# A change to a kernel

A Trainium2 kernel in Tile. Each change is traced through the code before it is run; then its result is given, and at the end why.

## The inputs

From the reference program:

~~~python
D_MODEL = 1024
BATCH = 1
SEQ = 1024
DEPTH = 1
HG_EXPAND = 128
HG_HEADS = D_MODEL // HG_EXPAND
HG_DK = HG_EXPAND
HG_DV = D_MODEL // HG_HEADS
HG_QK = HG_HEADS * HG_DK
HG_WIDTH = HG_HEADS * HG_DV
HG_CHUNK = 64
RET_HEADS = D_MODEL // 256
RET_DK = D_MODEL // RET_HEADS
RET_DV = 2 * RET_DK
RET_QK = RET_HEADS * RET_DK
RET_WIDTH = RET_HEADS * RET_DV
RET_CHUNK = 128
ROPE_BASE = 10000.0
D_FF = 4 * D_MODEL
DEEPNORM_ALPHA = (2 * DEPTH) ** 0.25
DEEPNORM_BETA = (8 * DEPTH) ** -0.25
LN_EPS = 1e-5
HEAD_NORM_EPS = 1e-6
ADA_SCALE = 0.1
IN_SIZES = (HG_QK, HG_QK, HG_WIDTH, HG_WIDTH,
            RET_QK, RET_QK, RET_WIDTH, RET_WIDTH,
            D_MODEL, D_MODEL)
IN_WIDTH = sum(IN_SIZES)
kernel_name = "hgrn2_retention_gated_hybrid_deepnorm_adaln"
_drawn_inputs = setup_inputs
def setup_inputs(seed: int = 0) -> dict:
    key = jax.random.key(seed)
    ks = jax.random.split(key, 20)
    f32 = jnp.float32
    def nrm(k, shape, scale):
        return jax.random.normal(k, shape, f32) * scale
    x = nrm(ks[0], (BATCH, SEQ, D_MODEL), 1.0)
    c = nrm(ks[1], (BATCH, D_MODEL), 1.0)
    positions = jnp.broadcast_to(jnp.arange(SEQ, dtype=jnp.int32), (BATCH, SEQ))
    lb_logits = nrm(ks[2], (DEPTH, HG_QK), 0.5)
    w_ada = nrm(ks[3], (DEPTH, D_MODEL, 6 * D_MODEL), ADA_SCALE * D_MODEL ** -0.5)
    b_ada = nrm(ks[4], (DEPTH, 6 * D_MODEL), 0.01)
    w_in = nrm(ks[5], (DEPTH, D_MODEL, IN_WIDTH), D_MODEL ** -0.5)
    w_pa = nrm(ks[6], (DEPTH, HG_WIDTH, D_MODEL), HG_WIDTH ** -0.5)
    w_pb = nrm(ks[7], (DEPTH, RET_WIDTH, D_MODEL), RET_WIDTH ** -0.5)
    w_o = nrm(ks[8], (DEPTH, D_MODEL, D_MODEL), DEEPNORM_BETA * D_MODEL ** -0.5)
    ln1_g = 1.0 + nrm(ks[9], (DEPTH, D_MODEL), 0.02)
    ln1_b = nrm(ks[10], (DEPTH, D_MODEL), 0.02)
    w_up = nrm(ks[11], (DEPTH, D_MODEL, D_FF), D_MODEL ** -0.5)
    b_up = nrm(ks[12], (DEPTH, D_FF), 0.02)
    w_down = nrm(ks[13], (DEPTH, D_FF, D_MODEL), DEEPNORM_BETA * D_FF ** -0.5)
    b_down = nrm(ks[14], (DEPTH, D_MODEL), 0.02)
    ln2_g = 1.0 + nrm(ks[15], (DEPTH, D_MODEL), 0.02)
    ln2_b = nrm(ks[16], (DEPTH, D_MODEL), 0.02)
    return {"x": x, "c": c, "positions": positions, "lb_logits": lb_logits,
            "w_ada": w_ada, "b_ada": b_ada, "w_in": w_in, "w_pa": w_pa, "w_pb": w_pb,
            "w_o": w_o, "ln1_g": ln1_g, "ln1_b": ln1_b, "w_up": w_up, "b_up": b_up,
            "w_down": w_down, "b_down": b_down, "ln2_g": ln2_g, "ln2_b": ln2_b}
def setup_inputs(seed=0):
    import zlib
    import numpy as np
    out = dict(_drawn_inputs(seed))
    spreads = {}
    factors = {'b_ada': 4.632,
     'ln1_g': 2.721,
     'ln1_b': 2.771,
     'b_up': 4.681,
     'b_down': 18.06,
     'ln2_g': 8.215,
     'ln2_b': 8.181}
    for name, (base, spread) in spreads.items():
        noise = np.random.default_rng([zlib.crc32(name.encode()), seed]).standard_normal(out[name].shape)
        drawn = base * np.exp(spread * noise) if base else spread * noise
        out[name] = __import__('jax').numpy.asarray(drawn.astype(out[name].dtype))
    for name, factor in factors.items():
        out[name] = (out[name] * factor).astype(out[name].dtype)
    return out
~~~

## The kernel

This version passes the check below. Parts that the changes do not touch are left out, as marked.

~~~python
import math
from contextlib import ExitStack
from itertools import chain
import numpy as np
import concourse.bass as bass
import concourse.tile as tile
from concourse import mybir
F32 = mybir.dt.float32
F32R = mybir.dt.float32r
I32 = mybir.dt.int32
U8 = mybir.dt.uint8
AF = mybir.ActivationFunctionType
# ... lines 13 to 15 left out
P = 128
# ... lines 17 to 65 left out
        half, quad = j // s % 4, j // (4 * s) == r // (2 * s)
# ... lines 67 to 70 left out
def weave(a, b, na, nb):
    da = db = False
    ia = ib = 0
    while not (da and db):
        if not da and (db or ia * nb <= ib * na):
            ia += 1
            da = next(a, a) is a
        elif not db:
            ib += 1
            db = next(b, b) is b
def drain(g):
    for _ in g:
        pass
# ... lines 84 to 87 left out
    def tile(self, shape, dtype=F32, **kw):
        n, size = math.prod(shape[1:]), 1 if dtype == U8 else 4
        full = -(-n * size // LINE) * LINE // size
        if full == n:
            return self.pool.tile(list(shape), dtype, **kw)
        t = self.pool.tile([shape[0], full], dtype, **kw)[:, :n]
        return t if len(shape) == 2 else t.rearrange("p (a b) -> p a b", a=shape[1])
class Trunk:
    def __init__(self, ctx, tc, ins, out):
        self.ctx, self.tc, self.nc, self.i, self.out = ctx, tc, tc.nc, ins, out
# ... lines 98 to 102 left out
    def tick(self, flush=False):
        for p in self.pend:
            p[0] -= 1
        while True:
            due = next((p for p in self.pend if flush or p[0] <= 0), None)
            if due is None:
                return
            self.pend.remove(due)
            due[1]()
    def uid(self, s):
        self.n += 1
        return f"{s}_{self.n}"
    def pool(self, name, side=None, stack=None, **kw):
        p = (stack or self.ctx).enter_context(self.tc.tile_pool(name=name, bufs=1, side=side, **kw))
        return p if kw else Pool(p)
    def ps(self, tag, shape=(P, 512)):
        bufs = {"d": 3, "a": 2, "b": 1, "c": 2}[tag]
        t = self.psum.tile([P, 512], F32, tag="ps_" + tag, bufs=bufs, name=self.uid("ps" + tag))
        return t[:shape[0], :shape[1]]
    def ut(self, dt=F32R, k=4):
        t = self.up.tile([P, 2048], dt, tag="U", bufs=N_LARGE, name=self.uid("U"))
        return t.rearrange("p (k t) -> p k t", k=k)
# ... lines 125 to 133 stand in the diff
        mm(out, wh, ul, start=False, stop=False, skip_group_check=more)
        return r, mm(out, wl, uh, start=False, stop=stop, skip_group_check=more)
    def pieces(self, w, r0, c0):
        return [w[r0 + 512 * i:r0 + 512 * i + 512, c0:c0 + 256].rearrange("(k p) c -> p k c", p=P) for i in (0, 1)]
    def spec_T(self, w, r0, c0, key, place=("w", "w")):
        tiles = []
        for t in (0, 1):
            ops = []
            for i in (0, 1):
                src = (lambda a, t=t: a[:, :, t * P:(t + 1) * P])
                ops.append(((lambda d, i=i: d.rearrange("p (k c) -> p k c", k=8)[:, 4 * i:4 * i + 4, :]), i, src))
            tiles.append((key + (t,), place[t], ops))
        return self.pieces(w, r0, c0), tiles
    def spec_N(self, w, r0, c0, key):
        tiles = [(key + (i,), "w", [((lambda d: d.rearrange("p (k c) -> p k c", k=4)), i, (lambda a: a))]) for i in (0, 1)]
        return self.pieces(w, r0, c0), tiles
# ... lines 150 to 155 left out
    def specs_S(self, groups):
        V = self.nc.vector
        out, blocks = [], []
        for w, c0, key, inter in groups:
# ... lines 160 to 166 left out
            blocks.append({
# ... lines 168 to 171 left out
                "S2": lambda r, blk=blk, both=both, st=st: both("S2", st["S1"], blk(r[0], 0), ALU.subtract),
                "S3": lambda r, blk=blk, both=both: both("S3", blk(r[0], 0), blk(r[0], 1), ALU.subtract),
                "S4": lambda r, blk=blk, both=both, st=st: both("S4", blk(r[1], 0), st["S2"], ALU.subtract)})
        for g, (w, c0, key, inter) in enumerate(groups):
# ... lines 176 to 183 left out
            out.append(("next", (nk + ("A12",), "s", blocks[g + 1]["A12"])))
            out.append(("here", tail[0]))
        return out
    def specs_N7(self, w, c0, key):
        V = self.nc.vector
        out, kept = [], {}
        pc = lambda i, q, c: w[512 * i + 256 * q:512 * i + 256 * q + 256, c0 + 512 * c:c0 + 512 * c + 512].rearrange("(k p) c -> p k c", p=P)
        def pair(a, b, op, to=None):
# ... lines 192 to 194 left out
        def s1(kk):
            def f(r):
                kept[kk] = pair(r[0][:, kk % 2], r[1][:, kk % 2], ALU.add)
                return kept[kk]
            return f
        makes = (("A12", ((1, 0),), lambda kk: lambda r: r[0][:, kk % 2]),
                 ("A11", ((0, 0),), lambda kk: lambda r: r[0][:, kk % 2]),
                 ("S1", ((0, 1), (1, 1)), s1),
                 ("S2", ((0, 0),), lambda kk: lambda r: pair(kept[kk], r[0][:, kk % 2], ALU.subtract, kept[kk])),
                 ("S4", ((1, 0),), lambda kk: lambda r: pair(r[0][:, kk % 2], kept[kk], ALU.subtract)),
                 ("S3", ((0, 0), (0, 1)), lambda kk: lambda r: pair(r[0][:, kk % 2], r[1][:, kk % 2], ALU.subtract)),
# ... lines 206 to 211 left out
    def build_stream(self, phases, early):
# ... lines 213 to 215 left out
        for phase, specs in enumerate(phases):
            base = 0
            for pcs, tiles in specs:
                if pcs in ("next", "here"):
                    b = base + (2 if pcs == "next" else 0)
# ... lines 221 to 247 left out
    def _split_to(self, n):
        while self.w_split < min(n, len(self.w_tiles)):
# ... lines 250 to 258 left out
            if place == "s":
                hi = self.sp.tile([P, 512], F32R, tag="bh", bufs=6, name=self.uid("bh"))
                lo = self.sp.tile([P, 512], F32R, tag="bl", bufs=6, name=self.uid("bl"))
                src = ops(raws)
                if len(src.shape) == 3:
                    hi, lo = (a.rearrange("p (k c) -> p k c", k=4) for a in (hi, lo))
                self.split(hi, lo, src)
                self.w_done[self.w_split] = (hi, lo)
                self.w_split += 1
                continue
            if place == "U":
                t = self.ut(k=2)
                hi, lo = t[:, 0], t[:, 1]
            else:
                hi = self.wp.tile([P, 1024], F32R, tag="wh", bufs=3, name=self.uid("wh"))
                lo = self.wp.tile([P, 1024], F32R, tag="wl", bufs=3, name=self.uid("wl"))
            for d, i, s in ops:
                self.split(d(hi), d(lo), s(raws[i]))
            self.w_done[self.w_split] = (hi, lo)
            self.w_split += 1
    def W(self, key, k=8, ahead=2):
# ... lines 280 to 286 left out
        hi, lo = r
        v = (lambda x: x.rearrange("p (k c) -> p k c", k=k))
        return v(hi), v(lo)
    def dense_T(self, wh, wl, half, rhs=None, tag="d"):
# ... lines 291 to 296 left out
    def pieces_T(self, wh, wl, half):
        pd = self.ps("d")
        for k in range(KT):
            uh, ul = self.ublk(k, half)
            self.mm3(pd, wh[:, k], wl[:, k], uh, ul, k == 0, k == KT - 1)
            if k in (1, 3, 5):
                yield
        return pd
    def combine(self, name, f):
        hi, lo = self.ut(), self.ut()
        self.cb[name] = (hi, lo)
        for j in (0, 2):
            self.split(hi[:, j:j + 2], lo[:, j:j + 2], f[:, j:j + 2])
            yield
    def combos(self, Bf, tiles):
        V = self.nc.vector
        def sub(out, a, b):
            for j in (0, 2):
                V.tensor_tensor(out[:, j:j + 2], a[:, j:j + 2], b[:, j:j + 2], op=ALU.subtract)
        t1 = Bf["B11"]
        sub(t1, Bf["B12"], t1)
        yield
        yield from self.combine("T1", t1)
        yield "T1"
# ... lines 321 to 324 left out
        yield
        yield from self.combine("T2", t2)
        yield from self.combine("T3", t3)
        t4 = tiles()
        for j in range(4):
            V.tensor_tensor(t4[j], Bf["B21"][:, j], t2[:, j], op=ALU.subtract)
        self.cb["T4"] = hi, lo = self.ut(), self.ut()
        for j in range(4):
            self.split(hi[:, j], lo[:, j], t4[j])
            if j % 2:
                yield
    def product(self, pd, key, name, cb, first):
        wh, wl = self.W(key + (name,), ahead=4)
        uh, ul = self.cb[cb]
        for k in range(4):
            self.mm3(pd, wh[:, k], wl[:, k], uh[:, k], ul[:, k], first and k == 0, k == 3, more=not first)
    def et(self):
        return self.ev.tile([P, 512], F32, tag="e", bufs=self.e_bufs, name=self.uid("e"))
    def keep(self, src):
        t = self.et()
        self.nc.scalar.activation(t, src, AF.Copy)
        return t
    def seven(self, groups):
        V = self.nc.vector
        Z = self.ps("c")
        self.product(Z, groups[0][0], "A12", "B21", True)
# ... lines 351 to 357 stand in the diff
            x1 = self.keep(X)
            put(0, 0, Z, x1)
            Y = self.ps("a")
            self.product(Y, key, "S1", "T1", True)
            x3 = self.keep(Y)
            yield
            self.product(X, key, "S2", "T2", False)
            x2 = self.keep(X)
            self.product(Y, key, "S4", "B22", False)
            put(0, 1, Y, x2)
            yield
            last = g + 1 == len(groups)
            if last:
                Z = self.ps("c")
                self.product(Z, key, "A22", "T4", True)
                z = self.keep(Z)
# ... lines 374 to 382 left out
            yield
    def natural(self, key, put):
        V = self.nc.vector
        Y, X = [self.ps(c) for c in "aacc"], [self.ps(c) for c in "dddb"]
        z, x2, p5 = [], [], []
        def add(bank, kept, t, c):
            V.tensor_tensor(kept, bank, kept, op=ALU.add)
            put(t, c, kept)
        for name, cb, banks, first in (("A12", "B21", Y, True), ("A11", "B11", X, True), ("S1", "T1", Y, True),
# ... lines 392 to 394 left out
            for kk in range(4):
# ... lines 396 to 399 left out
                yield
            for t in range(4):
                if name == "A12":
                    z.append(self.keep(Y[t]))
                elif name == "A11":
                    add(X[t], z[t], t, 0)
                elif name == "S1":
                    p5.append(self.keep(Y[t]))
                elif name == "S2":
                    x2.append(self.keep(X[t]))
                elif name == "S4":
                    add(Y[t], x2[t], 4 + t, 0)
                elif name == "S3":
# ... lines 413 to 419 left out
    def consts(self):
# ... lines 421 to 432 left out
        self.ident = self.cst[:, K_ID:K_ID + P]
# ... lines 434 to 440 left out
        nc.tensor.transpose(pc, crow, self.ident[:8, :8])
# ... lines 442 to 449 left out
    def columns(self):
        nc, cp = self.nc, self.cp
        pc = self.ps("c", (P, P))
        nc.tensor.transpose(pc, self.rows, self.ident)
        nc.vector.tensor_copy(self.cols, pc)
    def forget_bound(self):
# ... lines 456 to 459 left out
        nc.vector.tensor_tensor(e, l, l, op=ALU.subtract)
# ... lines 461 to 464 left out
        nc.vector.tensor_tensor(self.lb, e, e, op=ALU.subtract)
# ... lines 466 to 479 left out
    def start(self):
# ... lines 481 to 492 left out
        for gi, (k0, nk) in enumerate(groups):
# ... lines 494 to 508 left out
            elif gi == 2:
# ... lines 510 to 530 left out
        def turn(k, hf):
            gi, kk = where[k]
            xg = loads[gi][0]
            pt = self.ps("c")
            for t in range(4):
                nc.tensor.transpose(pt[:, t * P:(t + 1) * P], xg[4 * hf + t][:, kk * P:(kk + 1) * P], self.ident)
            u = Bf[blocks[2 * (k // 4) + hf]][:, k % 4]
            nc.scalar.activation(u, pt, AF.Identity,
# ... lines 539 to 541 left out
            self.split(uh, ul, u)
# ... lines 543 to 550 left out
        for k in range(KT):
# ... lines 552 to 563 left out
            if k >= 4 and k < 7:
                next(combos)
# ... lines 566 to 572 left out
    def start_end(self, banks, combos):
# ... lines 574 to 584 left out
        drain(combos)
    def use_gate(self, dst, silu):
        def use(m, half, src, bank):
# ... lines 588 to 594 left out
    def use_turned(self, dst):
        kept = {}
        def use(m, half, src, bank):
            if m == 0:
                kept[half] = src
# ... lines 600 to 602 left out
            pe, po = kept[half], src
# ... lines 604 to 608 left out
            V.tensor_tensor(t[0], t[0], t[2], op=ALU.subtract)
# ... lines 610 to 614 left out
    def reload(self):
        t = self.ut(F32)
        self.nc.sync.dma_start(t.rearrange("p k t -> p (k t)"), self.b12_d)
        yield from self.combine("B12", t)
    def h_dense(self, h):
# ... lines 620 to 623 left out
        yield from self.h_cols(p, "hq", hd)
        yield from self.h_cols(p, "hf", hd)
    def h_cols(self, p, what, hd):
# ... lines 627 to 632 left out
        elif what == "hf":
            s["f"] = self.hp.tile([P, T], F32, tag="f", bufs=2, name=self.uid("f"))
            s["k"] = self.hp.tile([P, T], F32, tag="k", bufs=2, name=self.uid("k"))
        for hf in (0, 1):
            sl = slice(hf * 512, hf * 512 + 512)
            pd = yield from self.pieces_T(wh, wl, hf)
            if what == "hf":
# ... lines 640 to 643 left out
                nc.scalar.activation(s["k"][:, sl], s["k"][:, sl], AF.Copy, scale=self.omlb[:, h:h + 1])
# ... lines 645 to 649 left out
            yield
# ... lines 651 to 655 left out
    def h_rec(self, p, hd):
# ... lines 657 to 661 left out
        V = nc.vector
        fv = f.rearrange("p (b two) -> p two b", two=2)
        V.tensor_tensor(q[:, 2], q[:, 1], fv[:, 1], op=ALU.mult)
        yield
# ... lines 666 to 670 left out
        for bk in range(4):
            pa = ps[bk].rearrange("p (c w b) -> p c w b", c=2, w=3)
            for c in (0, 1):
                n = 2 * bk + c
                r = nc.tensor.matmul(pa[:, c], k[:, n * P:(n + 1) * P], q[:, :, n * 64:(n + 1) * 64], start=True, stop=True)
                if n == 0:
                    self.tc.keep_in_program_order(r)
# ... lines 678 to 692 left out
        for ln, sz in enumerate(H_SIZES):
# ... lines 694 to 704 left out
            yield
            ps = banks()
            for bk in range(4):
                for c in (0, 1):
# ... lines 709 to 712 left out
                    if n == 0:
                        self.tc.keep_in_program_order(r)
# ... lines 715 to 726 left out
            yield
# ... lines 728 to 735 left out
        yield
        kt, g = [], []
        for hf, tag in ((0, "b"), (1, "a")):
            pb = self.ps(tag)
            for c in range(4):
                cs = slice(hf * 512 + c * P, hf * 512 + c * P + P)
                r = nc.tensor.transpose(pb[:, c * P:(c + 1) * P], k[:, cs], self.ident)
                if c == 0:
                    self.tc.keep_in_program_order(r)
            kt.append(self.hp.tile([P, 512], F32, tag="kt", bufs=2, name=self.uid("kt")))
            nc.scalar.activation(kt[hf], pb, AF.Copy)
            g.append(self.hp.tile([P, 512], F32, tag="g", bufs=3, name=self.uid("g")))
            nc.sync.dma_start(g[hf], self.hg_d[h][:, hf * 512:hf * 512 + 512])
        yield
        vn = lambda n: v[:, n, hd * P:(hd + 1) * P]
        states = [None]
        for hf, tag in ((0, "a"), (1, "c")):
            pu = self.ps(tag)
            for c in range(4 - hf):
                r = nc.tensor.matmul(pu[:, c * P:(c + 1) * P], kt[hf][:, c * P:(c + 1) * P], vn(4 * hf + c), start=True, stop=True)
                if c == 0:
                    self.tc.keep_in_program_order(r)
# ... lines 758 to 766 left out
            yield
        for hf, tag in ((0, "c"), (1, "a")):
            po = self.ps(tag)
            prev = None
            for c in range(4):
# ... lines 772 to 775 left out
                else:
                    self.tc.keep_in_program_order(r)
# ... lines 778 to 781 left out
            nc.scalar.activation(ob, po.rearrange("p (c e) -> p c e", c=4), AF.Copy)
            sq = self.hp.tile([P, 512], F32, tag="ot", bufs=2, name=self.uid("sq")).rearrange("p (c e) -> p c e", c=4)
# ... lines 784 to 787 left out
            self.later(2, lambda ob=ob, rs=rs: [nc.scalar.activation(ob[:, c], ob[:, c], AF.Copy, scale=rs[:, c:c + 1]) for c in range(4)])
            self.later(H_DEFER, lambda ob=ob, hf=hf: self.h_out(h, hf, ob, g[hf]))
            yield
# ... lines 791 to 795 left out
    def h_out(self, h, hf, ob, g):
        nc = self.nc
        pb = self.ps("b")
        for c in range(4):
            r = nc.tensor.transpose(pb[:, c * P:(c + 1) * P], ob[:, c, :], self.ident)
            if c == 0:
                self.tc.keep_in_program_order(r)
        ot = self.hp.tile([P, 512], F32, tag="ot", bufs=2, name=self.uid("ot"))
        nc.vector.tensor_tensor(ot, pb, g, op=ALU.mult)
        nc.gpsimd.dma_start(self.oh_d[h][:, hf * 512:hf * 512 + 512], ot)
    def h_head_rec(self, h):
        for _ in self.h_rec(h // 2, h % 2):
            self.tick()
            yield
        while h == HH - 1 and self.pend:
            self.tick()
            yield
    def gate_proj(self, what, dst, ms):
        nc = self.nc
        for m in ms:
            wh, wl = self.W((what, m // 2, m % 2))
            for hf in (0, 1):
                pd = yield from self.pieces_T(wh, wl, hf)
                sg = self.wp.tile([P, 512], F32, tag="gate", bufs=2, name=self.uid("gate"))
                nc.scalar.activation(sg, pd, AF.Sigmoid)
                nc.gpsimd.dma_start(dst[m][:, hf * 512:hf * 512 + 512], sg)
                yield
    def h_merge(self):
        nc = self.nc
        o = []
        for e in range(KT):
# ... lines 827 to 834 stand in the diff
            for hf in (0, 1):
                sl = slice(hf * 512, hf * 512 + 512)
                sg = self.wp.tile([P, 512], F32, tag="gate", bufs=2, name=self.uid("sga"))
                nc.sync.dma_start(sg, self.ga_d[m][:, sl])
                pd = self.dense_T(wh, wl, hf, rhs)
                nc.vector.tensor_tensor(sg, pd, sg, op=ALU.mult)
                nc.gpsimd.dma_start(self.y1_d[m][:, sl], sg)
                yield
    def rotary(self):
        nc = self.nc
        V = nc.vector
        MAG = 12582912.0
        TWO_PI = 2.0 * math.pi
        def parts(v, bits):
            out = []
            for b in bits:
                if b is None:
# ... lines 852 to 868 left out
        pin = self.tc.keep_in_program_order
        for s in range(T // W):
# ... lines 871 to 874 left out
            pin(V.tensor_copy(a, pi))
# ... lines 876 to 880 left out
            yield
            for c in q16[:2]:
                pin(V.tensor_scalar(y, m, sgn * c, None, op0=ALU.mult))
                reduce(y, n)
                V.tensor_tensor(a, a, y, op=ALU.add)
                yield
            pin(V.scalar_tensor_tensor(a, m, sgn * q16[2], a, op0=ALU.mult, op1=ALU.add))
# ... lines 888 to 893 left out
            yield
    def rt(self, tag, shape, bufs, dt=F32):
        pool = self.ra if tag in ("ot", "rg", "stat") else self.rp
        return pool.tile(list(shape), dt, tag="r_" + tag, bufs=bufs, name=self.uid(tag))
# ... lines 898 to 901 left out
    def r_qk(self, h):
# ... lines 903 to 907 left out
        for hf in (0, 1):
            for n in (2 * hf, 2 * hf + 1):
                pb = self.ps("a")
                for c in (0, 1):
                    for e in (0, 1):
                        cc = 2 * n + c
                        nc.tensor.transpose(pb[:, c * 256 + e * P:c * 256 + (e + 1) * P], k[:, e, cc * P:(cc + 1) * P], self.ident)
                self.split(nh[:, n], nl[:, n], pb)
                st["kn"].append(tuple(a[:, n].rearrange("p (c d) -> p c d", c=2) for a in (nh, nl)))
            self.r_scores(h, hf, q, k)
            yield
    def r_scores(self, h, hf, q, k):
# ... lines 920 to 929 left out
        sf = self.rt("t", (P, 4, P), 2)
        nc.vector.tensor_tensor(sf, pa.rearrange("p (c i) -> p c i", c=4),
                                self.cst[:, K_CAUSAL:K_CAUSAL + P].unsqueeze(1).to_broadcast([P, 4, P]), op=ALU.mult)
        sh, sl = self.rt("sh", (P, 4, P), 2, F32R), self.rt("sl", (P, 4, P), 2, F32R)
        self.split(sh, sl, sf)
        self.rst[h]["s"].append((sh, sl))
    def behind(self, a, b):
        self.tc.add_manual_dep(a.ins, b.ins.name, mybir.DependencyInfo(mybir.DependencyClass.NoSync, mybir.DependencyReason.DATA),
                               reason="accumulation groups of one bank in turn")
    def r_v(self, h, n):
        nc = self.nc
        v = self.rt("v", (P, 512), 3)
        nc.sync.dma_start(v, self.rv_d[n * P:(n + 1) * P, 512 * h:512 * h + 512])
        hi, lo = self.rt("vh", (P, 512), 2, F32R), self.rt("vl", (P, 512), 2, F32R)
        sc = self.cst[:, K_VSC + h * 8 + n:K_VSC + h * 8 + n + 1]
        nc.scalar.activation(hi, v, AF.Copy, scale=sc)
        nc.vector.scalar_tensor_tensor(lo, v, sc, hi.bitcast(F32), op0=ALU.mult, op1=ALU.subtract)
        return hi, lo
    def r_head(self, h):
        nc, V = self.nc, self.nc.vector
# ... lines 950 to 954 left out
        yield from self.r_qk(h)
# ... lines 956 to 958 left out
        for n in range(8):
# ... lines 960 to 965 left out
            if n < 7:
# ... lines 967 to 969 left out
                for e in (0, 1):
# ... lines 971 to 973 left out
                    ns.append(self.rt("g", (P, 512), 4))
                    nc.scalar.activation(ns[e], G[e], AF.Copy)
# ... lines 976 to 982 left out
            nc.scalar.activation(of, po, AF.Copy, scale=self.cst[:, K_OSC + h * 8 + n:K_OSC + h * 8 + n + 1])
            self.r_norm(h, n, of)
            self.tick()
            yield
    def r_norm(self, h, n, of):
        nc, V = self.nc, self.nc.vector
        stat = self.rt("stat", (P, 16), 4)
        b6, mv, rs = stat[:, 0:6], stat[:, 8:10], stat[:, 12:13]
        V.bn_stats(b6, of)
        V.bn_aggr(mv, b6)
        V.tensor_scalar(rs, mv[:, 1:2], HEAD_EPS, None, op0=ALU.add)
        nc.gpsimd.tensor_tensor(rs, rs, self.mhalf[:, :1], op=ALU.pow)
        self.later(2, lambda: V.tensor_scalar(of, of, mv[:, 0:1], rs, op0=ALU.subtract, op1=ALU.mult))
        rg = self.rt("rg", (P, 4, P), 2)
        nc.sync.dma_start(rg, self.rg_d[h].rearrange("(e p) t -> p e t", p=P)[:, :, n * P:(n + 1) * P])
        self.later(4, lambda: self.r_out(h, n, of, rg))
    def r_out(self, h, n, of, rg):
        nc = self.nc
# ... lines 1001 to 1007 stand in the diff
        ap = self.aw
        parts = [(s, g, q) for s, g in ADA_ORDER for q in range(4)]
        loaded = {}
        def load(n):
            s, g, q = parts[n]
            c0 = s * D + 256 * g
            t = loaded[n] = ap.tile([P, 2, 256], F32, tag="adw", bufs=2, name=self.uid("adw"))
            self.nc.sync.dma_start(t, self.i["w_ada"][256 * q:256 * q + 256, c0:c0 + 256].rearrange("(k p) c -> p k c", p=P))
        load(0)
        load(1)
        yield
        ends = None
        for n, (s, g, q) in enumerate(parts):
            if q == 0:
                acc = ap.tile([P, 256], F32, tag="adacc", bufs=2, name=self.uid("acc"))
            w = loaded.pop(n)
            for j in (0, 1):
                r = self.ada_step(acc, w[:, j], 2 * q + j, q + j == 0)
                if j == 0:
                    self.tc.keep_in_program_order(r)
# ... lines 1028 to 1033 left out
            yield
# ... lines 1035 to 1058 left out
        self.nc.vector.tensor_tensor(ya, src, gb, op=ALU.mult)
        self.nc.gpsimd.tensor_tensor(ya, ya, y1, op=ALU.add)
    def merge_seven(self):
        nc, V = self.nc, self.nc.vector
        ADD, SUB = ALU.add, ALU.subtract
# ... lines 1064 to 1076 left out
        def prepare(n):
            s, jj, p = seq[n]
            left, right = stages[s][p][:2]
            if p == 0:
                raws[jj] = self.W(("pb", s, jj), ahead=2)
            r = raws[jj]
            tmp = lambda: self.mp.tile([P, 2, 512], F32, tag="s1", bufs=2, name=self.uid("s1"))
            if left == "S1":
                src = s1[jj] = tmp()
                V.tensor_tensor(src, r[0], r[1], op=ADD)
            elif left == "S2":
                if jj % 2 == 0:
                    S2.append(self.ut(F32))
                src = s2(jj)
                V.tensor_tensor(src, s1[jj], r[2], op=SUB)
            elif left == "S4":
                src = s2(jj)
                V.tensor_tensor(src, r[0], src, op=SUB)
            elif left == "S3":
                src = tmp()
                V.tensor_tensor(src, r[1], r[2], op=SUB)
            else:
                src = r[0]
            wh, wl = (self.wp.tile([P, 2, 512], F32R, tag=t, bufs=3, name=self.uid(t)) for t in ("wh", "wl"))
            self.split(wh, wl, src)
            u = self.mp.tile([P, 4, 512], F32R, tag="mv", bufs=3, name=self.uid("mv"))
            src = B({"T1": "B11", "T2": "B11", "T3": "B12", "T4": "B21"}.get(right, right), jj)
            self.split(u[:, 0:2], u[:, 2:4], src)
            if right == "B11":
                V.tensor_tensor(src, B("B12", jj), src, op=SUB)
            elif right == "B21":
                V.tensor_tensor(B("B12", jj), B("B22", jj), B("B12", jj), op=SUB)
            elif right == "T1":
                V.tensor_tensor(src, B("B22", jj), src, op=SUB)
            elif right == "T2" and jj < 2:
                V.tensor_tensor(B("B21", jj), B("B21", jj), src, op=SUB)
            elif right == "T3" and jj < 2:
                V.tensor_tensor(B("B21", jj + 2), B("B21", jj + 2), B("B11", jj + 2), op=SUB)
            parts[n] = wh, wl, u
        def multiply(n):
            s, jj, p = seq[n]
            bank, first = stages[s][p][2:]
            if bank not in banks:
                banks[bank] = [self.ps(c) for c in {"X": "dddb", "Y": "aacc"}[bank]]
            elif first and jj == 0:
                banks[bank] = [self.ps(c) for c in "aacc"]
            wh, wl, u = parts.pop(n)
            for j in (0, 1):
                for c in range(4):
                    cs = slice(c * P, c * P + P)
                    self.mm3(banks[bank][c], wh[:, j, cs], wl[:, j, cs], u[:, j], u[:, 2 + j],
                             first and jj == 0 and j == 0, jj == 3 and j == 1, more=not first)
        def copy(q, half, bank):
            for c in range(4):
                nc.scalar.activation(self.y[q, half][:, c], banks[bank][c], AF.Copy)
        def add(q, half, bank):
            for c in range(4):
                ya = self.y[q, half][:, c]
                V.tensor_tensor(ya, ya, banks[bank][c], op=ADD)
        gates = []
        prepare(0)
        prepare(1)
        for n, (s, jj, p) in enumerate(seq):
            if n + 2 < len(seq):
                prepare(n + 2)
            multiply(n)
            if s == 0:
                self.tick()
                self.tick()
            if n == 1:
                self.tick(True)
# ... lines 1148 to 1156 left out
            bank = stages[s][p][2]
            if (s, p) == (0, 0):
                copy(0, 1, bank)
            elif (s, p) == (1, 0):
                copy(0, 0, bank)
# ... lines 1162 to 1165 left out
            elif (s, p) == (2, 0):
                copy(1, 0, bank)
            elif (s, p) == (2, 1):
                copy(0, 0, bank)
            elif (s, p) == (3, 0):
                add(0, 0, bank)
                gates += [(0, 0, c) for c in range(4)]
            elif (s, p) == (3, 1):
                add(1, 0, bank)
# ... lines 1175 to 1181 left out
        nc, V = self.nc, self.nc.vector
# ... lines 1183 to 1187 left out
    def out_proj(self, first):
        nc, V, i = self.nc, self.nc.vector, self.i
# ... lines 1190 to 1216 left out
        def y_parts(t):
            yh = self.wp.tile([P, 8, P], F32R, tag="wh", bufs=3, name=self.uid("yh"))
            yl = self.wp.tile([P, 8, P], F32R, tag="wl", bufs=3, name=self.uid("yl"))
            for q in (0, 1):
                ks = slice(4 * q, 4 * q + 4)
                self.split(yh[:, ks], yl[:, ks], self.y[q, t // 4][:, :, t % 4 * P:t % 4 * P + P])
# ... lines 1223 to 1226 left out
        for t in range(8):
# ... lines 1228 to 1234 left out
                cs = slice(ch * 512, ch * 512 + 512)
                po = self.ps("d" if t else "c")
                for k in range(KT):
                    self.mm3(po, yh[:, k], yl[:, k], self.wo[k][0][:, 0, cs], self.wo[k][1][:, 0, cs], k == 0, k == KT - 1)
                V.tensor_tensor(z[:, cs], po, g1[:, cs], op=ALU.mult)
                V.scalar_tensor_tensor(z[:, cs], xt[:, cs], ALPHA, z[:, cs], op0=ALU.mult, op1=ALU.add)
                V.bn_stats(stat[:, 6 * ch:6 * ch + 6], z[:, cs])
            mv, rs = self.norm_stats(stat)
            nm = stat[:, 24:25]
            V.scalar_tensor_tensor(nm, mv[:, 0:1], -1.0, rs, op0=ALU.mult, op1=ALU.mult)
            nc.scalar.activation(z, z, AF.Identity, scale=rs, bias=nm)
            if t < 6:
                x_rows(t + 2)
            self.tick()
            if t == 0:
                cf = coefs()
# ... lines 1251 to 1258 stand in the diff
        ts = slice(tl * P, (tl + 1) * P)
        if tl == 0:
            for q in (0, 1):
                self.u2f[f"B{q + 1}{hf + 1}"] = self.ut(F32)
# ... lines 1263 to 1269 stand in the diff
                                     scale=A[:, kk:kk + 1], bias=B[:, kk:kk + 1])
        zp = self.op.tile([P, D], F32, tag="zp", bufs=1, name=self.uid("zp"))
        V.tensor_tensor(zp, z, RA, op=ALU.mult)
        V.tensor_tensor(zp, zp, RB, op=ALU.add)
        nc.gpsimd.dma_start(self.z2_d[t], zp)
        if t == 3:
            self.u2 = self.second_parts(0)
        elif t > 3:
            next(self.u2, None)
    def second_parts(self, hf):
        for q in (0, 1):
            b = f"B{q + 1}{hf + 1}"
            yield from self.combine(b, self.u2f[b])
    def keep_h(self, j, name, t):
        self.nc.gpsimd.dma_start(self.h_d[j][name], t)
    def use_square(self, j, tile, last):
        V = self.nc.vector
        h = {}
        def use(m, half, src, bank):
            nc = self.nc
            i = 2 * j + m
            t = tile() if bank else src
            nc.scalar.activation(t, src, AF.Relu, bias=self.cols[:, B_UP + i:B_UP + i + 1])
            nc.scalar.activation(t, t, AF.Square)
            h[(half, m)] = t
            name = f"L{half + 1}{m + 1}"
            if name != "L21":
                self.keep_h(j, name, t)
            if name == "L21":
                h["S3"] = tile()
                V.tensor_tensor(h["S3"], h[(0, 0)], t, op=ALU.subtract)
                self.keep_h(j, "S3", h["S3"])
            elif name == "L22":
                s1, s2 = h[(1, 0)], tile()
                V.tensor_tensor(s1, s1, t, op=ALU.add)
                self.keep_h(j, "S1", s1)
                V.tensor_tensor(s2, s1, h[(0, 0)], op=ALU.subtract)
                self.keep_h(j, "S2", s2)
                h["S2"] = s2
            if (m, half) == last:
                s4 = tile()
                V.tensor_tensor(s4, h[(0, 1)], h["S2"], op=ALU.subtract)
                self.keep_h(j, "S4", s4)
# ... lines 1313 to 1325 stand in the diff
        banks = {"Y": [self.ps(c) for c in "aacc"], "X": [self.ps(c) for c in "dddb"]}
        J = FT // 2
        stages = ((("L12", "R21", "Y", True), ("L11", "R11", "X", True)),
                  (("S1", "T1", "Y", True), ("S2", "T2", "X", False)),
                  (("S4", "R22", "Y", False), ("S3", "T3", "X", False)),
                  (("L22", "T4", "X", False),))
        seq = [(s, j, p) for s, st in enumerate(stages) for j in range(J) for p in range(len(st))]
        t2 = [self.ut(F32) for _ in range(J // 4)]
        T2 = [t2[j // 4][:, j % 4] for j in range(J)]
        loaded, parts, raws = {}, {}, {}
        def load(n):
            s, j, p = seq[n]
            t = loaded[n] = self.hp.tile([P, 512], F32, tag="hr", bufs=4, name=self.uid("hr"))
            nc.sync.dma_start(t, self.h_d[j][stages[s][p][0]])
        def prepare(n):
            s, j, p = seq[n]
            left, right = stages[s][p][:2]
            if n + 3 < len(seq) and n + 3 not in loaded:
                load(n + 3)
            if p == 0 and s < 3:
                raws[j] = self.W(("dn", s, j))
            r = raws.get(j)
            tmp = lambda: self.hp.tile([P, 512], F32, tag="tf", bufs=2, name=self.uid("tf"))
            if right == "R21":
                src = r[0][:, 1]
            elif right == "R11":
                src = r[0][:, 0]
            elif right == "T1":
                src = self.t1 = tmp()
                V.tensor_tensor(src, r[0][:, 512:], r[0][:, :512], op=ALU.subtract)
            elif right == "T2":
                src = T2[j]
                V.tensor_tensor(src, r[1], self.t1, op=ALU.subtract)
            elif right == "R22":
                src = r[0][:, 1]
            elif right == "T3":
                src = tmp()
                V.tensor_tensor(src, r[0][:, 1], r[0][:, 0], op=ALU.subtract)
                V.tensor_tensor(T2[j], r[1], T2[j], op=ALU.subtract)
            else:
                src = T2[j]
            u = self.ut()
            self.split(u[:, 0], u[:, 1], loaded.pop(n))
            self.split(u[:, 2], u[:, 3], src)
            parts[n] = u
        def multiply(n, tts, last):
            s, j, p = seq[n]
            bank, first = stages[s][p][2:]
            u = parts[n]
            for tt in tts:
                ts = slice(tt * P, tt * P + P)
                self.mm3(banks[bank][tt], u[:, 0, ts], u[:, 1, ts], u[:, 2], u[:, 3], first and j == 0, j == J - 1,
# ... lines 1378 to 1380 left out
        lo, up = slice(0, 512), slice(512, 1024)
        consts = {}
        def first_part(t, cs, bank=None):
            z = rows[t][:, cs]
            V.tensor_tensor(z, z if bank is None else bank, consts["g2"][:, cs], op=ALU.mult)
            zp = fp.tile([P, 512], F32, tag="zp", bufs=3, name=self.uid("zp"))
            nc.sync.dma_start(zp, self.z2_d[t][:, cs])
            V.tensor_tensor(z, z, zp, op=ALU.add)
            V.bn_stats(stats[:, t, 6 * (cs.start // 512):6 * (cs.start // 512) + 6], z)
        def second_part(t):
            mv, rs = self.norm_stats(stats[:, t])
            for cs in (lo, up):
                z = rows[t][:, cs]
                V.scalar_tensor_tensor(z, z, mv[:, 0:1], consts["lg"][:, cs], op0=ALU.subtract, op1=ALU.mult)
                V.scalar_tensor_tensor(z, z, rs, consts["lb"][:, cs], op0=ALU.mult, op1=ALU.add)
                nc.sync.dma_start(self.out[t * P:(t + 1) * P, cs], z)
        def keep(bank, t, cs):
            nc.scalar.activation(rows[t][:, cs], bank, AF.Copy)
        def add(bank, t, cs):
            V.tensor_tensor(rows[t][:, cs], rows[t][:, cs], bank, op=ALU.add)
# ... lines 1401 to 1408 stand in the diff
                prepare(n + AHEAD)
            if n == 4:
                for name, ap in (("g2", self.g_d[S_GATE2]), ("lg", i["ln2_g"]), ("lb", i["ln2_b"])):
                    consts[name] = self.row(fp, ap, name)
            if later:
                later.pop(0)()
            if s == 3 and j >= J - DOWN_TAIL:
                if j == J - 1:
                    for tt in range(4):
                        for m in range(n - DOWN_TAIL + 1, n + 1):
                            multiply(m, (tt,), True)
                        first_part(4 + tt, lo, banks["X"][tt])
                        second_part(4 + tt)
                continue
            multiply(n, range(4), j == J - 1)
            if j < J - 1:
                continue
            for tt in range(4):
                X, Y = banks["X"][tt], banks["Y"][tt]
                if (s, p) == (0, 0):
                    keep(Y, tt, lo)
                elif (s, p) == (0, 1):
                    add(X, tt, lo)
                    later.append(lambda tt=tt: first_part(tt, lo))
                elif (s, p) == (1, 0):
                    keep(Y, 4 + tt, up)
                elif (s, p) == (1, 1):
                    keep(X, tt, up)
                elif (s, p) == (2, 0):
                    add(Y, tt, up)
                    later.append(lambda tt=tt: first_part(tt, up))
                elif (s, p) == (2, 1):
# ... lines 1441 to 1444 left out
def build(ctx, tc, ins, out):
    k = Trunk(ctx, tc, ins, out)
# ... lines 1447 to 1464 left out
    w_in = ins["w_in"]
    kept = []
    for p in range(4):
        kept.append((("hg", p), C_HG + 256 * p, k.use_gate(lambda m, p=p: k.hg_d[2 * p + m], True)))
# ... lines 1469 to 1475 left out
    kept += light[8:]
    del light[8:]
    for h in range(RH):
        kept.append((("rq", h), C_RQ + 256 * h, k.use_turned(k.rq_d[h])))
        kept.append(light.pop(0))
        kept.append((("rk", h), C_RK + 256 * h, k.use_turned(k.rk_d[h])))
        kept.append(light.pop(0))
    first = [k.spec_T(w_in, 0, C_GB + 256 * m, ("gb", m)) for m in (0, 1)]
    plain = []
    for p in range(4):
        q = k.spec_T(w_in, 0, C_HQ + 256 * p, ("hq", p), ("w" if p else "U", "w"))
        f = k.spec_T(w_in, 0, C_HF + 256 * p, ("hf", p))
        plain.append(k.in_turn(q, f))
    for m in (2, 3):
        plain.append(k.spec_T(w_in, 0, C_GB + 256 * m, ("gb", m)))
    for n in range(10 * RH):
        if n in PA_STEPS[::2]:
            m = PA_STEPS.index(n) // 2
            pcs, tiles = k.spec_T(ins["w_pa"], 0, 256 * (m // 2), ("pa", m // 2))
            plain.append((pcs, tiles[:1]) if m % 2 == 0 else ("again", tiles[1]))
    lo, up = slice(0, 512), slice(512, 1024)
    pb = lambda i, jj, cs: ins["w_pb"][1024 * i + 256 * jj:1024 * i + 256 * jj + 256, cs].rearrange("(k p) c -> p k c", p=P)
    wo = lambda kk: k.spec_1(ins["w_o"][kk * P:(kk + 1) * P, :], ("wo", kk), "U")
    for st, blocks in enumerate((((0, lo),), ((1, lo),), ((0, up), (1, up), (0, lo)), ((1, lo), (0, lo), (0, up)), ((1, up),))):
        for jj in range(4):
            plain.append(([pb(i, jj, cs) for i, cs in blocks], [(("pb", st, jj), "raw", None)]))
            if st == 4:
                plain += [wo(kk) for kk in ((0,), (1,), (2, 3), (4, 5, 6, 7))[jj]]
    plain.append(k.spec_T(ins["w_up"], 0, 0, ("up", 0)))
    ups = [(("up", j), k.use_square(j, k.et, (1, 0))) for j in range(1, 16)]
    rest = k.specs_S([(ins["w_up"], 256 * key[1], key, False) for key, _ in ups])
    wd = ins["w_down"]
    two = lambda j, cs: wd[256 * j:256 * j + 256, cs].rearrange("(k p) c -> p k c", p=P)
    for st in range(3):
        for j in range(FT // 2):
            pcs = {0: [two(j, lo)],
                   1: [wd[256 * j:256 * j + P, :], wd[256 * j + P:256 * j + 256, up]],
                   2: [two(j, up), wd[256 * j + P:256 * j + 256, lo]]}[st]
            rest.append((pcs, [(("dn", st, j), "raw", None)]))
    wide = [(("hi",), C_HI, k.put_rows(k.hi_d, 0)), (("rv", 0), C_RV, k.put_rows(k.rv_d, 0)),
# ... lines 1516 to 1519 left out
    sevens += k.specs_S([(w_in, c0, key, key[0] in ("rq", "rk")) for key, c0, _ in kept])
    k.build_stream([first, sevens, plain, rest], {("hq", 0, 0): 1})
    with ExitStack() as sb:
# ... lines 1523 to 1532 left out
        with ExitStack() as se:
# ... lines 1534 to 1538 left out
            with ExitStack() as st:
                k.rt_p = k.pool("rotparts", "left", st)
                rotary = k.rotary()
                for n, _ in enumerate(chain(*(k.natural(key, put) for key, _, put in wide))):
                    if n >= 20 and n % 4 == 1:
                        next(rotary)
                drain(rotary)
            k.aw = k.pool("ada", "left", se)
            ada = k.ada_rest()
            for n, _ in enumerate(k.seven([(key, use) for key, _, use in kept])):
                if n // 3 < len(kept) and kept[n // 3][0][0] not in ("rq", "rk"):
                    next(ada, None)
                    if n % 3 == 2:
                        next(ada, None)
            drain(ada)
# ... lines 1554 to 1557 left out
    with ExitStack() as s:
        k.hp = k.pool("h", "right", s)
        drain(k.reload())
# ... lines 1561 to 1569 left out
        fill = chain(*(k.h_dense(h) for h in range(HH)), gb)
        for _ in range(16 + H_LEAD):
            next(fill)
        for h in range(HH):
            rec = k.h_head_rec(h)
            for n in H_FILL:
                next(rec)
                for _ in range(n):
                    next(fill)
            for _ in rec:
                next(fill)
    k.rst = {}
    k.o, k.wo, k.u2f = {}, [], {}
    with ExitStack() as sr:
        k.ra = k.pool("ra", "right", sr)
        with ExitStack() as s:
            k.rp = k.pool("r", "right", s)
# ... lines 1587 to 1594 stand in the diff
                if n == 10 * RH - 2:
                    drain(merge)
                    for half in (1, 0):
                        k.o_load(0, half)
                        k.o_load(1, half)
            drain(heads)
        for h, half in ((2, 1), (2, 0), (3, 0)):
            k.o_load(h, half)
        k.yp = k.pool("y", "right", sr)
        with ExitStack() as s:
            k.mp = k.pool("m", "right", s)
            first = k.merge_seven()
# ... lines 1607 to 1612 stand in the diff
        k.s_bufs = 4
# ... lines 1614 to 1620 stand in the diff
        sw.close()
        k.hp = k.pool("hparts", "left")
        with ExitStack() as se:
            k.ev = k.pool("ev2", "left", se)
            k.e_bufs = 14
            up = k.seven(ups)
            next(up)
            drain(combos)
            drain(up)
    k.fp = k.pool("ffn", "left")
    k.down_seven()
_INS = ["x", "c", "positions", "lb_logits", "w_ada", "b_ada", "w_in", "w_pa", "w_pb", "w_o", "ln1_g", "ln1_b",
        "w_up", "b_up", "w_down", "b_down", "ln2_g", "ln2_b"]
def kernel(**inputs):
    import concourse.bacc as bacc
    from concourse.bass_utils import run_bass_kernel_spmd
    nc = bacc.Bacc("TRN2", target_bir_lowering=False, num_devices=1)
# ... lines 1638 to 1656 left out
~~~

## The check

Each version is built for the chip and then run in the instruction-level simulator with its race detector on. The run must end, and the outputs must be finite and agree with the reference within bounds. A version can fail by a data race, a semaphore race, a deadlock, NaN or inf, wrong values, a read of memory that it has not written, or a refusal by the build. The simulator fills memory that was never written with NaN and refuses most reads of bytes that still belong to an earlier tile. Tile gives a tile its slot at its first write; tiles of one tag take their slots in the order in which the code first writes them, while other ready work may be reordered; a deadlock over slots is found when the kernel is built.

## Change 1, to the kernel above

~~~diff
--- before.py
+++ after.py
@@ -125,9 +125,9 @@
     def ublk(self, k, half):
         hi, lo = self.cb[("B11", "B12", "B21", "B22")[2 * (k // 4) + half]]
         return hi[:, k % 4], lo[:, k % 4]
-    def split(self, hi, lo, src):
-        self.nc.scalar.activation(hi, src, AF.Copy)
-        self.nc.vector.tensor_tensor(lo, src, hi.bitcast(F32), op=ALU.subtract)
+    def split(self, hi, lo, src, pin=lambda r: r):
+        pin(self.nc.scalar.activation(hi, src, AF.Copy))
+        pin(self.nc.vector.tensor_tensor(lo, src, hi.bitcast(F32), op=ALU.subtract))
     def mm3(self, out, wh, wl, uh, ul, start, stop, more=False):
         mm = self.nc.tensor.matmul
         r = mm(out, wh, uh, start=start, stop=False, skip_group_check=more)
@@ -351,7 +351,7 @@
         for g, (key, use) in enumerate(groups):
             def put(m, half, bank, kept):
                 t = self.et()
-                V.tensor_tensor(t, bank, kept, op=ALU.add)
+                self.last_sum = V.tensor_tensor(t, bank, kept, op=ALU.add)
                 use(m, half, t, False)
             X = self.ps("d")
             self.product(X, key, "A11", "B11", True)
@@ -827,8 +827,9 @@
             t = self.wr.tile([P, 1024], F32, tag="raw", bufs=4, name=self.uid("ohr"))
             nc.sync.dma_start(t, self.oh_d[e])
             o.append(self.ut(k=2))
-            self.split(o[e][:, 0], o[e][:, 1], t)
-        yield
+            self.split(o[e][:, 0], o[e][:, 1], t, self.tc.keep_in_program_order)
+            if e % 2:
+                yield
         rhs = lambda k, half: (o[k][:, 0, half * 512:half * 512 + 512], o[k][:, 1, half * 512:half * 512 + 512])
         for m in range(KT):
             wh, wl = self.W(("pa", m // 2, m % 2))
@@ -1001,7 +1002,7 @@
         pb = self.ps("a")
         for e in range(4):
             nc.tensor.transpose(pb[:, e * P:(e + 1) * P], of[:, e * P:(e + 1) * P], self.ident)
-        ot = self.rt("ot", (P, 4, P), 2)
+        ot = self.rt("ot", (P, 4, P), 3)
         nc.vector.tensor_tensor(ot, pb.rearrange("p (e t) -> p e t", e=4), rg, op=ALU.mult)
         nc.gpsimd.dma_start(self.or_d[h].rearrange("(e p) t -> p e t", p=P)[:, :, n * P:(n + 1) * P], ot)
     def ada_rest(self):
@@ -1251,8 +1252,6 @@
             self.later(1, lambda t=t, z=z: self.out_second(t, z, *cf))
             if t == 6:
                 self._split_to(self.w_next + 1)
-        self.tick(True)
-        drain(self.u2)
     def out_second(self, t, z, A, B, RA, RB):
         nc, V = self.nc, self.nc.vector
         hf, tl = t // 4, t % 4
@@ -1263,7 +1262,9 @@
         for q in (0, 1):
             pt = self.ps("a")
             for k in range(4):
-                nc.tensor.transpose(pt[:, k * P:(k + 1) * P], z[:, (4 * q + k) * P:(4 * q + k + 1) * P], self.ident)
+                r = nc.tensor.transpose(pt[:, k * P:(k + 1) * P], z[:, (4 * q + k) * P:(4 * q + k + 1) * P], self.ident)
+                if t == 7 and k == 0:
+                    self.tc.keep_in_program_order(r)
             for k in range(4):
                 kk = 4 * q + k
                 nc.scalar.activation(self.u2f[f"B{q + 1}{hf + 1}"][:, k, ts], pt[:, k * P:(k + 1) * P], AF.Identity,
@@ -1313,13 +1314,15 @@
         return use
     def up_plain(self):
         wt = [self.W(("up", 0, t)) for t in (0, 1)]
-        places = iter("rrrgggr")
-        tile = lambda: (self.tp.tile([P, 512], F32, tag="relu", bufs=3, name=self.uid("relu")) if next(places) == "r" else
+        places = iter("grrrgrg")
+        tile = lambda: (self.tp.tile([P, 512], F32, tag="relu", bufs=4, name=self.uid("relu")) if next(places) == "r" else
                         self.wp.tile([P, 512], F32, tag="gate", bufs=2, name=self.uid("relu")))
         use = self.use_square(0, tile, (1, 1))
         for half in (0, 1):
             for m in (0, 1):
                 use(m, half, self.dense_T(*wt[m], half), True)
+                if (half, m) == (0, 0):
+                    yield
     def down_seven(self):
         nc, V, i = self.nc, self.nc.vector, self.i
         fp = self.fp
@@ -1401,8 +1404,11 @@
         AHEAD = 5
         for n in range(3):
             load(n)
-        for n in range(AHEAD):
+        for n in range(3):
             prepare(n)
+        with self.tc.issue_after(self.last_sum.ins):
+            for n in range(3, AHEAD):
+                prepare(n)
         later = []
         for n, (s, j, p) in enumerate(seq):
             if n + AHEAD < len(seq):
@@ -1587,8 +1593,9 @@
             k.r_of = k.ut(F32)
             merge, heads = k.h_merge(), chain(*(k.r_head(h) for h in range(RH)))
             weave(fill, (next(heads) for _ in (0, 1)), 6, 1)
-            next(merge)
             for n in range(2, 10 * RH):
+                if n < 6:
+                    next(merge)
                 next(heads)
                 if n in PA_STEPS:
                     next(merge)
@@ -1607,6 +1614,10 @@
         with ExitStack() as s:
             k.op = k.pool("op", "right", s)
             k.out_proj(first)
+            plain = k.up_plain()
+            next(plain)
+            k.tick(True)
+            drain(k.u2)
     with ExitStack() as sh:
         k.w_phase = 3
         k.sp = k.pool("s2", "right", sh)
@@ -1614,7 +1625,7 @@
         with ExitStack() as s:
             k.tp = k.pool("tf", "right", s)
             drain(k.second_parts(1))
-            k.up_plain()
+            drain(plain)
             combos = k.combos(k.u2f, lambda: [k.hp.tile([P, 512], F32, tag="hr", bufs=4, name=f"t4{j}") for j in range(4)])
             while next(combos) != "T1":
                 pass
~~~

### Trace

1. The hunks, in order.
 - `split` gains `pin`, default identity, wrapped round its ScalarE copy and VectorE subtract.
 - `put` in `seven` stores its VectorE add as `self.last_sum`.
 - `h_merge` pins its eight splits and yields after e = 1, 3, 5, 7 instead of once; this touches tag `raw` and U tiles.
 - `r_out`: tag `r_ot` goes from 2 to 3 slots in `ra`.
 - `out_proj` loses `self.tick(True)` and `drain(self.u2)`.
 - `out_second`: the first transpose of each of the two banks is pinned for t = 7.
 - `up_plain` becomes a generator, with new places `"grrrgrg"`; `relu` goes from 3 to 4 slots, and `gate` stays at 2.
 - `down_seven`: prepares 3 and 4 are traced under `issue_after(self.last_sum.ins)`.
 - `build`: `next(merge)` runs at n = 2..5. After `out_proj` come `next(plain)`, `k.tick(True)` and `drain(k.u2)`, and later `drain(plain)` replaces `k.up_plain()`.

2. `split` and `pin`. Other callers pass three arguments and get the identity, so their instructions do not change. In `h_merge` the fourth argument is `self.tc.keep_in_program_order`, which elsewhere takes the result of an engine call, as here. The operands are unchanged. Closed.

3. `h_merge` trips. Old: one `next(merge)` covered e = 0..7. New: n = 2 gives e = 0, 1; n = 3 gives 2, 3; n = 4 gives 4, 5; n = 5 gives 6, 7 and stops at the yield after e = 7. `rhs` and the m loop follow on the next `next(merge)`, so all of `o[0..7]` exist before `o[k]` is read. Could a missing step leave the count short? Four nexts meet four yields, where one met one. `PA_STEPS` itself is left out. Should it hold an n below 6, `merge` would only run further ahead, still in its own order. `oh_d` is read through `dma_start(t, self.oh_d[e])`, no earlier in trace order than before, so its writers stay ahead of it. Closed by the matching counts.

4. `r_ot`. A `(P, 4, P)` F32 tile is 2,048 bytes per partition, so one more slot adds 2 KiB to `ra`. The pool total cannot be formed with lines left out. A further slot cannot lengthen a wait for a slot. Closed as small growth.

5. The places of `up_plain`, by `use` call in order (half, m):
 - (0,0): L11 takes `g`.
 - (0,1): `use(1, 0)`, L12, takes `r`.
 - (1,0): `use(0, 1)`, L21, takes `r`, and S3 takes `r`.
 - (1,1): L22 takes `g`, S2 takes `r`, and S4 takes `g` because `last` is (1, 1).

 That is g r r r g r g, seven draws from seven letters. `relu` has four tiles in four slots. `gate` has L11, L22 and S4 in two slots, so S4 needs a slot that L11 or L22 frees. L11's last read is `V.tensor_tensor(s2, s1, h[(0, 0)], ...)`, which precedes S4 and does not depend on it. No cycle over slots arises there. `self.tp` is looked up inside the lambda. The draw before the yield is `g`, from `wp`, so the `tf` pool is not needed until `drain(plain)`, which runs after it is opened. Closed.

6. What does the first part of `up_plain` read? `next(plain)` fetches `("up", 0, 0)` and `("up", 0, 1)`, then calls `self.dense_T(*wt[0], 0)` with no `rhs`. The body of `dense_T` is left out. `pieces_T` shows the plain form: `uh, ul = self.ublk(k, half)` for k = 0..7. `ublk` with half 0 gives `cb["B11"]` blocks 0..3 for k = 0..3 and `cb["B21"]` blocks 0..3 for k = 4..7. The `rhs` of `h_merge` takes the same (k, half). So the product needs B11 and B21 of the new `u2` complete.

7. Who writes those, and when? `second_parts(0)` is `yield from self.combine("B11", ...)` and then the same for `"B21"`. `combine` takes two U tiles, sets `self.cb[name]`, then for j = 0 and j = 2 splits blocks j:j+2 and yields. The steps are:
 - next 1: B11 blocks 0, 1;
 - next 2: B11 blocks 2, 3;
 - next 3: new B21 tiles entered in `cb`, blocks 0, 1;
 - next 4: B21 blocks 2, 3.

 `out_second` creates the generator at `if t == 3` without stepping it, then does `next(self.u2, None)` once for each of t = 4, 5, 6, 7.

8. How many of these calls have run when `out_proj` returns? In the loop `self.tick()` precedes `self.later(1, lambda t=t, z=z: self.out_second(t, z, *cf))`. At t = 0 the tick finds no such entry, and the entry for 0 follows. At t = 1 the tick takes that count to 0 and runs `out_second(0)`. At t = 4 it runs `out_second(3)`, which creates `u2`. At t = 5, 6 and 7 it runs `out_second(4)`, `(5)` and `(6)`: three steps. After t = 7's tick, `out_second(7)` is queued and nothing printed in the loop ticks again. The removed `self.tick(True)` was what ran it, giving step 4, with `drain(self.u2)` behind. `later` itself is left out; a longer delay would leave even fewer steps done.

9. Does the new caller make up the missing step before the read? Its order is `k.out_proj(first)`, `plain = k.up_plain()`, `next(plain)`, `k.tick(True)`, `drain(k.u2)`. The product is traced in `next(plain)`, and step 4 belongs to `tick(True)` after it. At the read, `cb["B21"]` names the new pair of U tiles with blocks 0 and 1 written. For k = 6, `hi[:, 2]` and `lo[:, 2]` are read, and for k = 7 `hi[:, 3]` and `lo[:, 3]`; none has a write earlier in the code.

10. Can scheduling put the split of blocks 2, 3 in front of those matmuls? Dependencies follow the traced accesses: the matmul's read comes first, and the later split is a write after a read, which has to wait for it. Besides that, step 4 follows `out_second(7)`, whose first transposes are pinned behind earlier work. Reordering only moves work with no dependency between, so it does not rescue the read. Nor does `cb["B21"]` still name the older u: `self.cb[name] = (hi, lo)` is set before the first split of that `combine`. The U slots are recycled through the kernel, so the bytes belong to an earlier tile or were never written.

11. `out_second(7)` after the product: its transposes use tag `a`, while the product uses tag `d` by default. Its values go to `u2f["B12"]` and `u2f["B22"]`, which `drain(k.second_parts(1))` splits before the other half of `plain`. That part closes. The half-1 blocks are safe, so the loss lies in half 0 alone.

12. `issue_after`. `last_sum` is set by every `put` of `seven`, and the last `up` group has run before `down_seven`. The edge goes from an earlier VectorE add to later VectorE instructions, so it forms no cycle by itself. `load` and `W` of prepares 3 and 4 keep their trace order. Closed.

13. Weighing. Slot counts, the place string, the merge steps and `issue_after` close on the printed lines. One fault stands, and it is met on every schedule: the first `up` product reads blocks 2 and 3 of the new B21 pair one generator step before they are split. The remaining doubt is whether a left-out line of `out_proj` advances `u2`; no printed line does. The forecast is a refused read of a partly written U tile in the simulator, ahead of any comparison of values.

Verdict before the run: it reads memory that it has not written, or goes out of bounds (chance of passing: 6 in 100).

### Result

The version read memory that it had not written, or went out of bounds.

~~~text
RuntimeError: Attempt to read data for sbuf tensor U_2682_14102 (id: 2175) accessed memory that's potentially conflicting with
  - U_2529_12974 (line 92, 
~~~

## Trying a fix

Steps 8 to 10 found it: U_2682_14102 (id 2175) is likely of the B21 pair, and its unwritten blocks still belong to U_2529_12974, whose entry is cut after line 92. The fourth step of `u2` must precede `next(plain)`; draining there leaves `out_second(7)` behind the product.

~~~diff
--- before.py
+++ after.py
@@ -1616,7 +1616,7 @@
             k.out_proj(first)
             plain = k.up_plain()
+            drain(k.u2)
             next(plain)
             k.tick(True)
-            drain(k.u2)
     with ExitStack() as sh:
         k.w_phase = 3
~~~

After three steps, `drain(k.u2)` splits blocks 2 and 3 of B21 from rows that `out_second(3)` finished, so the product reads complete pairs. It takes no further U tile, and the flush later meets an exhausted generator, which `next(self.u2, None)` allows. Doubts remain over left-out lines of `W`, now called before `w_phase` is 3, and over a second fault that the refused read hid. A pass is more likely than not. Chance of passing: 85 in 100.

The patched version passed the check.

The run confirms that draining `u2` before `next(plain)` removes the refused read, and no second fault showed; the patched version was not run on a chip. The patch cures the fault and adds no wait beyond the one that the read of B21 needs. It keeps the product ahead of `out_second(7)` and gives up no part of the change. A `drain(self.u2)` after the loop of `out_proj` would be another place. That left-out lines of `W` allow the earlier call rested on a guess, which the run bears out.

## Why change 1 failed

Tile orders a read only behind writes that stand earlier in the code, so every block of a tile must have its write traced before the product that reads it; a later split waits for that read instead. The rule comes from the traced accesses and the stated simulator behaviour. The removed `self.tick(True)` and `drain(self.u2)` protected these lines before the change. A chip would be harmed too: the matmul would take stale SBUF bytes into its sum.

The trace in hindsight. The forecast was right, and steps 7 to 9 decided it. The result settles the doubt of step 13, whether a left-out line of `out_proj` advances `u2`: none completes the pair in time. Step 6 inferred the default operands of `dense_T` from `pieces_T`, its body being left out; step 8 rested on `later`, also left out; step 10 on how dependencies follow the trace order. The message fits all three without naming the lines, and the pass of the patched version, which moves `drain(k.u2)` alone, bears them out. The pinned transposes that step 10 names as a further reason add nothing: the split of B21 blocks 2 and 3 reads rows that `out_second(3)` finished, and depends on no transpose of `out_second(7)`.

To carry over. When a consumer is moved ahead of a final flush or drain of a generator, count the `next` calls made before it against the yields needed to write every block it reads.
